# A change to a kernel

A Trainium2 kernel in Tile. Each change is traced through the code before it is run; then its result is given, and at the end why.

## The inputs

From the reference program:

~~~python
D_MODEL = 2048
BATCH = 1
SEQ = 512
DEPTH = 1
N_MIXERS = 4
PLE_DIM = 256
EPS = 1e-6
BLOCK = 128
SWA_HEADS = 32
SWA_KV_HEADS = 4
SWA_HEAD_DIM = 64
SWA_GROUP = SWA_HEADS // SWA_KV_HEADS
SWA_WIDTH = SWA_HEADS * SWA_HEAD_DIM
SWA_KV_WIDTH = SWA_KV_HEADS * SWA_HEAD_DIM
WINDOW = 128
REL_BUCKETS = 32
REL_MAX_DIST = 128
CONV_WIDTH = D_MODEL
CONV_TAPS = 3
SSM_WIDTH = D_MODEL
SSM_GROUP = 16
SSM_STATE = 64
SSM_GROUPS = SSM_WIDTH // SSM_GROUP
DT_MIN = 1e-3
DT_MAX = 1e-1
FOX_HEADS = 32
FOX_HEAD_DIM = 64
FOX_WIDTH = FOX_HEADS * FOX_HEAD_DIM
kernel_name = 'hybrid_swa_conv_s5_fox_trunk'
~~~

The reference program's inputs, by name, type and shape:

~~~text
x: float32 [1, 512, 2048]
p: float32 [1, 1, 512, 256]
norm_g: float32 [1, 2048]
final_g: float32 [2048]
rel_bias: float32 [32, 32]
swa_w_in: float32 [1, 2048, 4608]
swa_w_out: float32 [1, 2048, 2048]
swa_sinks: float32 [1, 32]
conv_w_in: float32 [0, 2048, 8192]
conv_kernel: float32 [0, 3, 2048]
conv_w_out: float32 [0, 2048, 2048]
ssm_w_in: float32 [0, 2048, 4096]
ssm_lam_re: float32 [0, 128, 64]
ssm_lam_im: float32 [0, 128, 64]
ssm_log_dt: float32 [0, 128]
ssm_b_re: float32 [0, 128, 64, 16]
ssm_b_im: float32 [0, 128, 64, 16]
ssm_c_re: float32 [0, 128, 16, 64]
ssm_c_im: float32 [0, 128, 16, 64]
ssm_d: float32 [0, 2048]
ssm_w_glu: float32 [0, 2048, 4096]
ssm_b_glu: float32 [0, 4096]
ssm_w_out: float32 [0, 2048, 2048]
fox_w_in: float32 [0, 2048, 8192]
fox_w_fg: float32 [0, 2048, 32]
fox_b_fg: float32 [0, 32]
fox_w_out: float32 [0, 2048, 2048]
ple_proj: float32 [1, 256, 2048]
ple_norm: float32 [1, 2048]
ple_gate: float32 [1, 2048, 2048]
~~~

## The kernel

This version passes the check below. Parts that the changes do not touch are left out, as marked.

~~~python
from contextlib import ExitStack
from functools import partial as partial_of
import numpy as np
import concourse.bass as bass
import concourse.tile as tile
from concourse import mybir
from concourse._compat import with_exitstack
F32 = mybir.dt.float32
F32R = mybir.dt.float32r
AF = mybir.ActivationFunctionType
ALU = mybir.AluOpType
AX = mybir.AxisListType
PSUM = bass.MemoryType.PSUM
D = 2048
S = 512
P = 128
KC = D // P
NB = S // P
HEADS = 32
KVH = 4
HD = 64
PAIRS = HEADS // 2
TWOS = PAIRS // 2
HB = P // 2
UNITS = S // HB
QB = P // 4
KEYS = P + QB
BUCKETS = 32
MAX_DIST = 128
WINDOW = 128
PLE = 256
EPS = 1e-6
MASKED = -3.0e38
TOEP = 384
WARM = 24
XW = S + 1 + 768
def bucket_of(dist):
    exact = BUCKETS // 2
    d = np.maximum(dist, 1).astype(np.float32)
    large = exact + (
        np.log(d / exact) / np.log(MAX_DIST / exact) * (BUCKETS - exact)
    ).astype(np.int32)
    large = np.minimum(large, BUCKETS - 1)
    return np.where(dist < exact, dist, large).astype(np.int32)
@with_exitstack
def trunk_kernel(ctx: ExitStack, tc: tile.TileContext, a: dict):
    nc = tc.nc
    def pool(name, bufs=1, **kw):
        return ctx.enter_context(tc.tile_pool(name=name, bufs=bufs, **kw))
# ... lines 50 to 53 left out
    others = {"s": banks_s.enter_context(tc.tile_pool(name="psum_s", bufs=2, space=PSUM))}
    pn = const.tile([P, KC], F32, name="pn")
# ... lines 56 to 59 left out
    more = mid.enter_context(tc.tile_pool(name="more", bufs=KC // 2))
    def quarter(name):
        return whole.tile([P, 4, S], F32, tag="quarter", name=name)
    def bank(name, tag):
        return others.get(tag, psum).tile([P, 512], F32, tag=tag, name=name)
    WE = 1024
    class Weights:
        def __init__(self, ahead):
            self.srcs, self.ahead, self.raw, self.made = [], ahead, [], []
            self.todo, self.asked, self.apart = [], 0, False
        def add(self, src):
            self.srcs.append(src)
        def load(self, upto):
            for i in range(len(self.raw), upto):
                self.raw.append(wpool.tile([P, WE], F32, tag="wraw", name=f"wraw{i}"))
                nc.sync.dma_start(self.raw[i], self.srcs[i])
        def _make(self, i):
            self.load(min(i + 2, len(self.srcs)))
            raw = self.raw[i]
            hi = wpool.tile([P, WE], F32R, tag="whi", name=f"whi{i}")
            lo = wpool.tile([P, WE], F32R, tag="wlo", name=f"wlo{i}")
            nc.scalar.copy(hi, raw)
            nc.vector.tensor_sub(lo, raw, hi.bitcast(F32))
            self.made.append(tuple(t.rearrange("p (k c) -> p k c", k=8) for t in (hi, lo)))
        def get(self, i):
            while self.asked <= min(i + self.ahead, len(self.srcs) - 1):
                self.todo.append(partial_of(self._make, self.asked))
                self.asked += 1
            while self.todo and not (self.apart and i < len(self.made)):
                self.todo.pop(0)()
            return self.made[i]
    W = Weights(ahead=2)
    def mm3(ps, sh, sl, mh, ml, first, last, more=False):
        nc.tensor.matmul(ps, sh, mh, start=first, stop=False, skip_group_check=more)
        nc.tensor.matmul(ps, sh, ml, start=False, stop=False, skip_group_check=more)
        nc.tensor.matmul(ps, sl, mh, start=False, stop=last, skip_group_check=more)
    sinkb = const.tile([P, TWOS], F32, name="sinkb")
    warm = const.tile([P, 1], F32, tag="one", name="warm")
# ... lines 98 to 113 left out
    rstd1 = const.tile([P, NB], F32, name="rstd1")
    ssq1 = const.tile([P, NB], F32, tag="sums", name="ssq1")
    def run(gen):
        for _ in gen:
            pass
    def rsqrt_mean(out, ssq, n, nm):
        w = out.shape[-1]
        of = nm if w == 1 else "r"
        ms, rt, y, t = (
            const.tile([P, 1 if w == 1 else NB], F32, tag=f"{v}_{of}", name=f"{v}_{nm}")[:, :w]
# ... lines 124 to 144 left out
    kvq = mid.enter_context(tc.tile_pool(name="kvq", bufs=1))
    rb = kvq.tile([P, S], F32, name="rb")
    pre = ExitStack()
    start_pool = pre.enter_context(tc.tile_pool(name="start", bufs=3))
    front = ExitStack()
    for k in range(KC):
# ... lines 151 to 156 left out
        both = start_pool.tile([P, 2 * 768], F32R, tag="w0s", name=f"w0s{k}")
        high_at, low_at = {512: 0, 0: 256, 256: 512}, {256: 768, 0: 1024, 512: 1280}
        def part_of(at, c, n=256):
            return both[:, at[c] : at[c] + n]
        def two_of(at):
            return both[:, min(at[0], at[256]) : max(at[0], at[256]) + 256].rearrange("p (n c) -> p n c", n=2)
        half = S // 2
        xw = start_pool.tile([P, XW], F32, tag="xw", name=f"xw{k}")
# ... lines 165 to 171 left out
        h = room.tile([P, S], F32R, tag="ah", name=f"xh{k}")
        l = room.tile([P, S], F32R, tag="al", name=f"xl{k}")
        h2, l2 = (v.rearrange("p (n c) -> p n c", n=2) for v in (h, l))
        def high(n=slice(0, 2)):
            nc.scalar.mul(h2[:, n], xr[:, n], g1)
        def low(n=slice(0, 2)):
            nc.vector.scalar_tensor_tensor(
                out=l2[:, n], in0=xr[:, n], scalar=g1, in1=h2[:, n].bitcast(F32), op0=ALU.mult, op1=ALU.subtract
            )
        def weights(c, n, cast):
            src = xw[:, w_at[c] : w_at[c] + n]
            to, rest = part_of(high_at, c, n), part_of(low_at, c) if n == 256 else two_of(low_at)[:, ::-1]
            cast(to, src)
            if n > 256:
                src, to = src.rearrange("p (n c) -> p n c", n=2), two_of(high_at)
            nc.vector.tensor_sub(rest, src, to.bitcast(F32))
        if k == 0:
            first, second = slice(0, 1), slice(1, 2)
# ... lines 190 to 251 left out
    Q = {}
    def evac_q(c, ps, to=None):
        to = ps if to is None else to
        d, u = divmod(c, 2)
        if u == 0:
            Q[d] = kvq.tile([P, S // QB, 4, QB], F32R, tag="q", name=f"q{d}", bufs=2)
        halves = slice(0, 64), slice(64, 128)
        def scaled():
            nc.vector.scalar_tensor_tensor(out=to, in0=ps, scalar=HD ** -0.5, in1=rb, op0=ALU.mult, op1=ALU.mult)
        def split(low):
            for e in range(2):
                src = to[halves[e]].rearrange("p (s q) -> p s q", q=QB)
                hi, lo = Q[d][halves[e], :, 2 * u + e], Q[d][halves[1 - e], :, 2 * u + e]
                if low:
                    nc.vector.tensor_sub(lo, src, hi.bitcast(F32))
                else:
                    nc.scalar.copy(hi, src)
# ... lines 269 to 279 left out
    both_kt = kvq.tile([P, 2, S], F32, name="kt")
    kt = [both_kt[:, t] for t in range(2)]
    K = {}
    def make_key(h):
        t, e = divmod(h, 2)
        k = K[h] = kvq.tile([P, S // QB, 2, QB], F32R, tag="k", name=f"k{h}", bufs=2)
        same = slice(64 * e, 64 * e + 64)
        def part(low):
            src = kt[t][same].rearrange("p (j k) -> p j k", k=QB)
            for o in (slice(0, 64), slice(64, 128)):
                if low:
                    nc.vector.tensor_sub(k[o, :, 1], src, k[same, :, 0].bitcast(F32))
                else:
                    nc.scalar.copy(k[o, :, 0], src)
        return partial_of(part, False), partial_of(part, True)
    heads = lambda v: v.rearrange("p (h d) -> p h d", h=KVH)
    V = [kvq.tile([P, KVH, 2, HD], F32R, name=f"V{t}") for t in range(NB)]
    def split(dst, v):
        return (
            lambda: nc.scalar.copy(dst[:, :, 0, :], heads(v)),
            lambda: nc.vector.tensor_sub(dst[:, :, 1, :], heads(v), dst[:, :, 0, :].bitcast(F32)),
        )
# ... lines 302 to 329 left out
    spsum = mid.enter_context(tc.tile_pool(name="psum_w", bufs=1, space=PSUM))
    operands = mid.enter_context(tc.tile_pool(name="operands", bufs=1, reuse_waits="tile"))
    apool = mid.enter_context(tc.tile_pool(name="attn", bufs=1, reuse_waits="tile"))
    U, T, PT, O, gates, biases = {}, {}, {}, {}, {}, {}
    DV = operands.tile([P, NB - 1, 2, KVH * 2 * HD], F32R, name="DV")
    twice = operands.tile([P, KVH * 2 * HD], F32R, name="twice")
    def spread_first():
        src = V[0][:HB].rearrange("p h l d -> p (h l d)").bitcast(F32)
        for o in range(2):
            nc.sync.dma_start(twice[HB * o : HB * o + HB].bitcast(F32), src)
    diffs = {}
    def make_diff(n):
        if n == 1:
            diffs["all"] = quarter("diffs").rearrange("p k t -> p (k t)")
        w = KVH * HD
        v = values[0] if n == 3 else diffs["all"][:, 3 * S + (n - 1) * w : 3 * S + n * w]
        lower, upper = slice(0, HB), slice(HB, P)
        nc.gpsimd.tensor_sub(v[lower], values[n][lower], values[n - 1][lower])
        nc.gpsimd.tensor_sub(v[upper], values[n - 1][upper], values[n][upper])
        dst = diffs["all"][:, (n - 1) * S : n * S].bitcast(F32R)
        diffs[n] = split(dst.rearrange("p (h l d) -> p h l d", h=KVH, l=2), v)
    def spread_diff(n):
        src = diffs["all"][:, (n - 1) * S : n * S]
        for b in range(2):
            for o in range(2):
                nc.sync.dma_start(DV[HB * o : HB * o + HB, n - 1, b].bitcast(F32), src[HB * b : HB * b + HB])
    def first_chores(i, step):
        if step == 0 and i < NB - 1:
            make_diff(i + 1)
        if step == 0 and i == 1:
            spread_first()
        if step and 1 <= i < NB:
            diffs[i][step - 1]()
        if step == 2 and 1 <= i - 1 < NB:
            spread_diff(i - 1)
        if step and 1 <= i - 2 < NB:
            split(V[i - 2], values[i - 2])[step - 1]()
    def load_bias(d):
        biases[d] = apool.tile([P, KEYS], F32, tag="bias", name=f"bias{d}", bufs=2)
        for h in range(4):
            src = bass.AP(
                tensor=tdram.tensor, offset=tdram.offset + (4 * d + h) * TOEP + P - QB, ap=[[1, QB], [1, KEYS]]
            )
            nc.sync.dma_start(biases[d][QB * h : QB * h + QB], src)
    def scores(i):
# ... lines 375 to 378 left out
        s_ps = spsum.tile([P, 2, S], F32, tag="w", name=f"s{i}")
# ... lines 380 to 384 left out
        W = KEYS + 2
        t = apool.tile([P, 2, W], F32, tag="t", name=f"t{i}", bufs=3)
        at = t[:, 0, 0:1]
        def two(of, stride, n):
            return bass.AP(tensor=at.tensor, offset=at.offset + of, ap=[at.ap[0], [stride, 2], [1, n]])
        def by_block(out, u, n):
            of = s_ps[:, u, : 2 * n].rearrange("p (j l k) -> p l j k", l=2, k=QB)
            return out.rearrange("p (j k) -> p j k", k=QB), of[:, 0], of[:, 1]
# ... lines 393 to 419 left out
        sm = apool.tile([P, 24], F32, tag="sm", name=f"sm{i}", bufs=4)
# ... lines 421 to 432 left out
        if not v:
            T[a] = operands.tile([P, 512], F32, tag="turned", name=f"turned{a}", bufs=2)
        to = T[a].rearrange("p (j v u q) -> p v u j q", j=4, v=2, u=2)[:, v]
        for u in range(2):
            out, src = to[:, u], pr[u].rearrange("p (j q) -> p j q", q=QB)
            if g == 0:
                out = to[:, 1, 2 * u : 2 * u + 2]
            if late and (g + u) % 2:
                out, src = (w.rearrange("p (x y) q -> p x y q", x=2) for w in (out, src))
# ... lines 442 to 444 left out
    def within(v, a):
        return v[:, :, QB if a % (UNITS // 2) == 0 else 0 :]
    def send(a):
        apart_of[a] = tc.dram_tile([P, 512], F32, name=f"turned_of{a}")
        nc.scalar.dma_start(*(within(v.rearrange("p (j x) -> p j x", j=4), a) for v in (apart_of[a], T.pop(a))))
    def fetch(a):
        back[a] = operands.tile([P, 512], F32, tag="back", name=f"back{a}", bufs=2)
        src = apart_of.pop(a).rearrange("(h k) (j x) -> j k h x", h=4, j=4)
        for j in range(4):
            to = back[a][QB * j : QB * j + QB].rearrange("p (h x) -> p h x", h=4)
            nc.sync.dma_start(within(to, a), within(src[j], a))
    def turn(i):
        g = i % UNITS
        a, v = divmod(i, 2)
        src = back[a].rearrange("p (h v x) -> p v h x", h=4, v=2)[:, v]
        r = operands.tile([P, 2, 256], F32R, tag="r", name=f"r{i}", bufs=2)
# ... lines 461 to 475 left out
        if g >= 2:
            own = operands.tile([P, 2, 256], F32R, tag="own", name=f"own{i}", bufs=2)
# ... lines 478 to 485 left out
        yield
        if own is not None:
            here, there = slice(HB, P), slice(0, HB)
            if g % 2 == 0:
                here, there = there, here
            nc.scalar.copy(own[there, 0], own[here, 1].bitcast(F32))
    def weigh(i):
# ... lines 493 to 496 left out
        if g == 0:
            U[d] = both_kt if d == 6 else apool.tile([P, 2, S], F32, tag="u", name=f"u{d}", bufs=2)
# ... lines 499 to 505 left out
        for low in range(2 if g else 0):
            nc.tensor.matmul(out, first, r[:, low], start=low == 0, stop=own is None and low == 1)
        if own is not None:
            nc.tensor.matmul(
                out, DV[:, n - 1, b, kv * 2 * HD : (kv + 1) * 2 * HD], own[:, 0], start=False, stop=True
            )
        yield
        if b:
            dst = U[d][:, :, n * P : (n + 1) * P].rearrange("p u (b q) -> p b u q", b=2)
            lower, upper = slice(0, 64), slice(64, 128)
            tmp = apool.tile([P, 2, 2, HB], F32, tag="tmp", name=f"tmp_{i}", bufs=1)
# ... lines 517 to 527 left out
    def gate_value(c):
        src = gates[c // 4][:, c % 4, :]
        nc.vector.scalar_tensor_tensor(
            out=src, in0=src, scalar=0.5, in1=U[c // 2][:, c % 2], op0=ALU.mult, op1=ALU.mult
        )
    def open_gate(c, ps):
        x = gates[c // 4][:, c % 4, :]
        def opened():
            nc.vector.scalar_tensor_tensor(out=x, in0=ps, scalar=1.0, in1=x, op0=ALU.add, op1=ALU.mult)
            open_gates.add(c)
            if c in weighed:
                idle.append(partial_of(gate_value, c))
        return (
            lambda: nc.vector.tensor_mul(x, ps, rb),
            lambda: nc.scalar.activation(ps, x, AF.Tanh, scale=0.5),
            opened,
        )
    def blk(t):
        return slice(t * P, (t + 1) * P)
    rooms = []
    ORDER_OUT, ORDER_PLE = (1, 7, 6, 5, 3, 2, 4), (1, 7, 2, 6, 5, 3, 4)
    summed, copies, adds = {}, [], []
    def block(nm, r, c, jj, m):
        r = r if nm == "w_out" else 3 - r
        return a[nm][2 * (c - 1) + jj, 4 * (r - 1) + m]
    SUMS = [("w_out", 7), ("w_out", 5), ("w_out", 6), ("w_out", 4), ("ple_gate", 7), ("ple_gate", 5)]
    BASE = {7: (1, 2), 5: (1, 1), 6: 7, 4: 6}
    MORE = {7: (2, 2), 5: (1, 2), 6: (1, 1), 4: (2, 1)}
    for nm, p in SUMS:
        for jj in range(2):
            for m in range(4):
                t = summed[nm, p, jj, m] = tc.dram_tile([P, WE], F32, name=f"{nm}_{p}_{jj}_{m}")
                copies.append((t, block(nm, *BASE[p], jj, m) if p in (7, 5) else summed[nm, BASE[p], jj, m]))
                adds.append((t, block(nm, *MORE[p], jj, m)))
    for m in range(4):
        summed["ple_gate", 6, 1, m] = tc.dram_tile([P, WE], F32, name=f"ple_gate_6_1_{m}")
    SUM_STEPS = 2 * len(copies) + 6
    SUMS_EARLY = 16
    def sum_weights(i):
        if i % 2 == 0 and i // 2 < len(copies):
            nc.sync.dma_start(*copies[i // 2])
        elif i % 2 == 1 and 0 <= i // 2 - 3 < len(adds):
            nc.gpsimd.dma_start(*adds[i // 2 - 3], accum_op=ALU.add, max_dma_last_dim=8192)
    class Pieces:
        def __init__(self):
            self.specs, self.base, self.made, self.grown, self.due = [], {}, {}, {}, []
        def add(self, kind, srcs, key=None):
            self.specs.append((kind, srcs, key))
        def _prepare(self, i):
# ... lines 577 to 583 left out
            else:
                if kind == "seed":
                    t = self.grown[key] = rooms[0].tile([P, WE], F32, tag="grown", name=f"grown{i}", bufs=8)
                else:
                    self.raws += 1
                    if far_from <= i < far_to:
                        t = rooms[0].tile([P, WE], F32, tag="grown", name=f"braw{i}", bufs=8)
                    elif rooms and i >= far_to and self.raws % 4 == 0:
                        t = rooms[0].tile([P, WE], F32, tag="fourth", name=f"braw{i}")
                    else:
                        t = wpool.tile([P, WE], F32, tag="wraw", name=f"braw{i}")
                nc.sync.dma_start(t, src)
            self.base[i] = t
        def _split(self, i):
            raw = self.base.pop(i)
            hi = wpool.tile([P, WE], F32R, tag="whi", name=f"bhi{i}")
            lo = wpool.tile([P, WE], F32R, tag="wlo", name=f"blo{i}")
            n = raw.shape[-1]
            nc.scalar.copy(hi[:, :n], raw)
            nc.vector.tensor_sub(lo[:, :n], raw, hi[:, :n].bitcast(F32))
            self.made[i] = tuple([t[:, :512], t[:, 512:]] for t in (hi, lo))
        def split_last(self, k, hi, lo):
            i = len(self.specs) - 8 + k
            raw = self.base.pop(i)
            nc.scalar.copy(hi, raw)
            nc.vector.tensor_sub(lo, raw, hi.bitcast(F32))
            self.made[i] = tuple([t[:, :512], t[:, 512:]] for t in (hi, lo))
        done = raws = 0
        def ahead(self, i):
            last = len(self.specs) - 9
            for n in range(max(i, 0), min(i + 6, last) + 1):
                kind = self.specs[n][0]
                if n not in self.base and n >= self.done and kind not in ("grow", "again", "emb") and (kind == "seed" or n <= i + (5 if far_from <= n < far_to else 4 if i >= far_to else 3)):
                    self._prepare(n)
            first = at_ple[ORDER_PLE[0], 0][0] - 4
            if first <= i < first + 4 and seeds[i - first] not in self.base:
                self._prepare(seeds[i - first])
            while self.done <= min(i + 2, last):
                self._split(self.done)
                self.done += 1
        def get(self, i):
            self.ahead(i)
            key = self.specs[i][2]
            if key is not None:
                n = next((n for n in range(i + 1, len(self.specs)) if self.specs[n][2] == key), None)
                if n is not None:
                    self.due.append((i + (2 if self.specs[i][0] == "seed" else 3), n))
                    self.due.sort()
            while self.due and self.due[0][0] <= i:
                self._prepare(self.due.pop(0)[1])
            return self.made.pop(i)
    B = Pieces()
    def add_stage(nm, order):
        at = {}
        for p in order:
            for jj in range(2):
                at[p, jj] = []
                for m in range(4):
                    at[p, jj].append(len(B.specs))
                    if (nm, p, jj, m) in summed:
                        src = summed[nm, p, jj, m]
                    else:
                        src = block(nm, *{1: (1, 1), 2: (2, 1), 3: (2, 2), 6: (1, 1), 4: (2, 1)}[p], jj, m)
                    growing = () if nm == "w_out" else (7, 6, 4)
                    kind = "one" if p not in growing else "seed" if p == growing[0] else "grow"
                    if kind == "grow" and (nm, p, jj, m) in summed:
                        kind = "again"
                    B.add(kind, src, (nm, jj, m) if p in growing else None)
                    if nm == "w_out" and (p, jj, m) in EMBED_AT:
                        at.setdefault("embed", []).append(len(B.specs))
                        B.add("emb", None)
        return at
    EMBEDS = {
        (6, 1): [(1, 1)], (5, 0): [(5, 0)], (5, 1): [(5, 1)], (3, 0): [(3, 0)], (3, 1): [(3, 1)],
    }
    EMBED_AT = [
# ... lines 660 to 665 left out
    class Forms:
        def __init__(self, quarters, nm):
            self.q, self.nm, self.made = quarters, nm, {}
        def steps(self, p):
            self.made[p] = []
            for h in range(2):
                a11, a21, a12, a22 = (
                    self.q[v][:, :, c : c + 256] if v in self.q else None for v in (h, 2 + h) for c in (0, 256)
                )
                src, sub = {
                    1: (a11, None), 7: (a11, (a21, a11)), 6: (a11, (a22, a11)),
                    5: (a21, (a21, a22)), 3: (a11, (a12, a11)), 4: (a22, None), 2: (a12, None),
                }[p]
                if sub:
                    nc.vector.tensor_sub(src, *sub)
                    yield
                for n in range(2):
                    v = src[:, 2 * n : 2 * n + 2]
                    fh = acts.tile([P, 2, 256], F32R, tag="ah", name=f"fh{self.nm}{p}_{h}{n}")
                    fl = acts.tile([P, 2, 256], F32R, tag="al", name=f"fl{self.nm}{p}_{h}{n}")
                    if p == 1:
                        nc.scalar.mul(fh, v, -1.0)
                        nc.vector.scalar_tensor_tensor(
                            out=fl, in0=v, scalar=-1.0, in1=fh.bitcast(F32), op0=ALU.mult, op1=ALU.subtract
                        )
                    else:
                        nc.scalar.copy(fh, v)
                        nc.vector.tensor_sub(fl, v, fh.bitcast(F32))
                    self.made[p].append((fh, fl))
                    yield
    out_forms = Forms(gates, "o")
    first_form = out_forms.steps(1)
    def projections():
        parts = {}
        for m, (kind, c) in enumerate(kinds):
            while any(v in chores for v in parts.get(m - 2, ())):
                chores.pop(0)()
            ps = bank(f"{kind}ps{c}", "p")
            for k in range(KC):
                if m == len(kinds) - 1 and k % 8 == 0:
                    B.ahead(k // 8 - 2)
                if m == len(kinds) - 1 and 2 <= k:
                    next(first_form, None)
                wh, wl = W.get(2 * m + k // 8)
                mm3(ps, wh[:, k % 8, :], wl[:, k % 8, :], xh[k], xl[k], k == 0, k == KC - 1)
                if k == KC - 1:
                    if kind == "g" and c % 4 == 0:
                        gates[c // 4] = quarter(f"gate{c // 4}")
                    parts[m] = (evac_q if kind == "q" else open_gate)(c, ps)
                    chores.extend(parts[m])
                yield
    proj = projections()
    load_bias(0)
    W.apart = True
    for n in range(KC):
        next(proj)
        if n % 4 == 3 and W.todo:
            W.todo.pop(0)()
    blocks = TWOS * UNITS
    def sums_in(i):
        if i == 0:
            return range(0, SUMS_EARLY, 2)
        if i < 4:
            return range(4 * i + 3, min(4 * i + 7, SUMS_EARLY), 2)
        n, of = SUM_STEPS - SUMS_EARLY, blocks
        return range(SUMS_EARLY + (i - 4) * n // of, SUMS_EARLY + (i - 3) * n // of)
    left = KC * (len(kinds) - 1)
    def some(of, n=1):
        for _ in range(min(n, len(of))):
            of.pop(0)()
    softmax = iter(())
    total = left
    turned = iter(())
    for i in range(blocks + 7):
        before, softmax = softmax, scores(i) if i < blocks else iter(())
        value = weigh(i - 7) if 7 <= i else iter(())
        next(value, None)
        next(softmax, None)
        next(turned, None)
        next(before, None)
        next(softmax, None)
        first_chores(i, 0)
        if i in (6, 20, 36):
            idle.extend(make_key(1 + i // 16))
        share = total * (i + 1) // (blocks + 6) - total * i // (blocks + 6) if i < blocks + 6 else 0
        left -= share
        for n in range(max(share, 6)):
            if n < share:
                next(proj)
            if n == 4 and i % 2 == 0 and 2 <= i <= blocks:
                send(i // 2 - 1)
            if n == 2 and i % 2 == 0 and 4 <= i <= blocks + 2:
                fetch(i // 2 - 2)
            if n == 2:
                next(turned, None)
            if n == 1:
                next(before, None)
            if n == 2:
                next(value, None)
            if n == 0:
                some(W.todo)
            if n in (0, 4):
                first_chores(i, 1 + n // 4)
                some(chores or idle)
            if n == 2 and len(chores) > 1:
                some(chores)
            if n == 3:
                next(softmax, None)
            if n == 5:
                next(softmax, None)
            if n == 2:
                turned = turn(i - 5) if 5 <= i < blocks + 5 else iter(())
                next(turned, None)
        if i < blocks + 4:
            for n in sums_in(i):
                sum_weights(n)
    for _ in proj:
        pass
    while chores or idle:
        some(chores or idle)
    during.close()
    mid.close()
    others["s"] = pool("psum_s2", space=PSUM, bufs=2, reuse_waits="tile")
    late = pool("late", reuse_waits="tile")
    rooms.append(late)
    x1s = late.tile([P, 4, NB, 512], F32, name="x1s")
    x1 = [x1s[:, j] for j in range(4)]
    ssq2 = const.tile([P, NB, 4], F32, name="ssq2")
    ssq3 = const.tile([P, NB, 5], F32, name="ssq3")
    chain = {}
    def banks(p, jj, nm):
        if p in (6, 5, 3):
            return chain[jj]
        tag = "sp"[jj] if p not in (7, 2) else "to"[jj] if nm == "o" else "o" if p == 2 else "t"
        ps = [bank(f"{nm}{p}_{jj}_{tb}", tag) for tb in range(2)]
        if p == 1:
            chain[jj] = ps
        return ps
    later = []
    def some_later(parts):
        for _ in range(-(-len(later) // parts)):
            later.pop(0)()
    def unit(p, jj, at, forms, todo, between=lambda m, ps: None):
        ps = banks(p, jj, forms.nm)
        f = forms.made[p]
        first = p not in (6, 5, 3)
        for m in range(4):
            bh, bl = B.get(at[p, jj][m])
            for kk in range(2):
                k = 2 * m + kk
                fh, fl = f[m]
                for tb in range(2):
                    mm3(ps[tb], fh[:, kk, blk(tb)], fl[:, kk, blk(tb)], bh[kk], bl[kk], first and k == 0, k == 7, not first)
            some_later(4 - m)
            todo()
            between(m, ps)
        return ps
    def load_x(j, queue):
        queue.dma_start(x1[j], a["x"].rearrange("(t p) d -> p t d", p=P)[:, :, j * 512 : (j + 1) * 512])
    def partial(nm):
        return late.tile([P, 2, 2, 512], F32, tag="partial", name=nm, bufs=3)
    s1, s2, s7 = partial("s1"), partial("s2"), partial("s7")
    squares_due = []
    root_due = None
    soon = {}
    ROOT_AT = (6, 0, 2), (6, 1, 0)
    def squares(t, j):
        nc.scalar.activation(s2[:, 1, t % 2], x1[j][:, t, :], AF.Square, accum_out=ssq2[:, t, j : j + 1])
    hT, swapped = {}, {}
    SQ = P // 4
    apart, gathered = {}, {}
    def turn_blocks(j, th):
        room = {(2, 1): s2, (0, 1): s1}.get((j, th))
        if room is not None:
            t = room[:, 0].rearrange("p n c -> p (n c)")
        else:
            t = late.tile([P, WE], F32, tag="e", name=f"blocks{j}_{th}", bufs=2)
        to = t.rearrange("p (a k t q) -> p t k a q", a=4, k=4, t=2)
        for tb in range(2):
            assert not missing[j, 2 * th + tb]
            src = x1[j][:, 2 * th + tb, :].rearrange("p (k a q) -> p k a q", k=4, a=4)
            nc.vector.transpose(to[:, tb], src)
        apart[j, th] = tc.dram_tile([P, WE], F32, name=f"apart{j}_{th}")
        nc.gpsimd.dma_start(apart[j, th], t)
    def gather_blocks(j, th):
        src = apart[j, th].rearrange("(b i) (a x) -> a i b x", b=4, a=4)
        room = s1[:, j % 2] if not th else s7[:, 0 if j == 1 else j % 2] if j != 0 else s2[:, 0]
        to = gathered[j, th] = room.rearrange("p n c -> p (n c)")
        for quad in range(4):
            nc.gpsimd.dma_start(to[SQ * quad : SQ * quad + SQ].rearrange("p (b x) -> p b x", b=4), src[quad])
    def scale_turned(j, th):
        if j not in hT:
            hT[j] = swapped[(j + 2) % 4] = quarter(f"hT{j}")
        src = gathered[j, th].rearrange("p (b k t q) -> p k b t q", b=4, k=4, t=2)
        for n in range(4):
            to = hT[j][:, n, th * 256 : th * 256 + 256].rearrange("p (t b q) -> p b t q", t=2, b=4)
            nc.scalar.mul(to, src[:, n], pn[:, 4 * j + n : 4 * j + n + 1])
    turns_at = {
        (2, 0, 0): [(turn_blocks, 2, 0)], (2, 0, 1): [(turn_blocks, 3, 0)],
        (2, 0, 2): [(gather_blocks, 2, 0), (turn_blocks, 2, 1)], (2, 0, 3): [(gather_blocks, 3, 0), (turn_blocks, 3, 1)],
        (2, 1, 0): [(gather_blocks, 2, 1)], (2, 1, 1): [(scale_turned, 2, 0), (gather_blocks, 3, 1)],
        (2, 1, 2): [(scale_turned, 3, 0)],
        (4, 0, 0): [(turn_blocks, 0, 0), (scale_turned, 2, 1)], (4, 0, 1): [(scale_turned, 3, 1)],
        (4, 0, 2): [(gather_blocks, 0, 0), (turn_blocks, 1, 0)], (4, 1, 0): [(gather_blocks, 1, 0)],
        (1, 0, 0): [(scale_turned, 0, 0), (turn_blocks, 0, 1)],
        (1, 0, 1): [(gather_blocks, 0, 1), (turn_blocks, 1, 1)],
        (1, 0, 2): [(gather_blocks, 1, 1), (scale_turned, 1, 0)],
        (1, 1, 2): [(scale_turned, 0, 1)], (7, 0, 1): [(scale_turned, 1, 1)],
    }
    def turns_due(at):
        for part, j, th in turns_at.get(at, ()):
            part(j, th)
    ple_forms = Forms(swapped, "g")
    ple_first = ple_forms.steps(1)
    missing = {(j, t): {(0, 0): 2, (1, 0): 3, (0, 1): 1, (1, 1): 2}[t // 2, j // 2] for j in range(4) for t in range(NB)}
    def add_to_x(j, t, sign, ps):
        xt = x1[j][:, t, :]
        if sign > 0:
            nc.vector.tensor_add(xt, ps, xt)
        else:
            nc.vector.tensor_sub(xt, xt, ps)
        missing[j, t] -= 1
        if not missing[j, t]:
            if j >= 2 and t >= 2:
                squares(t, j)
            else:
                squares_due.append(partial_of(squares, t, j))
    embeds = {
        (c, jj): tc.dram_tile([P, 2, 512], F32, name=f"embeds{c}_{jj}") for c in (1, 5, 3, 4) for jj in range(2)
    }
    class Embedding:
        def __init__(self, at):
            self.at, self.done = at, 0
            flat = lambda v: v.rearrange("p a b c -> p (a b c)")
            v1, v7 = flat(s1), flat(s7)
            self.b1, self.b4, self.b5 = v7[:, :512], v7[:, 512:WE], v7[:, WE:]
            self.b2, self.b3 = v1[:, :WE], v1[:, WE:]
            self.p = s2[:, 0]
            self.forms, self.X, self.temp = {}, {}, {}
            self.next = 0
        def src(self, r, c, jj):
            return a["ple_proj"][(r - 1) * P : r * P, (2 * (c - 1) + jj) * 512 : (2 * (c - 1) + jj + 1) * 512]
        def left(self):
            self.left_of = late.tile([P, 2, 512], F32, tag="spare", name="left_of")
        def prepare(self, step):
            b1, b4, b5 = self.b1, self.b4, self.b5
            (b20, b21), (b30, b31) = ((v[:, :512], v[:, 512:]) for v in (self.b2, self.b3))
            b50, b51 = b5[:, :512], b5[:, 512:]
            load = nc.sync.dma_start
            add = partial_of(nc.gpsimd.dma_start, accum_op=ALU.add)
            src = self.src
            if step == "p":
                load(self.p, a["pT"])
            elif step == "forms":
                self.make_forms()
            elif step == "load0":
                load(b4, src(1, 2, 0))
                load(b31, src(2, 2, 0))
                load(b1, src(1, 1, 0))
                load(b20, src(2, 1, 0))
            elif step == "sums0":
                load(b50, src(2, 1, 0))
                load(b51, src(1, 1, 1))
                nc.vector.tensor_add(b30, b4, b31)
                nc.vector.tensor_add(b21, b30, b1)
                add(b4, src(1, 1, 0))
                add(b50, b21)
                B.base.update(zip(self.at, (b1, self.b2, self.b3, b4, b5)))
            elif step == "load1":
                load(b1, src(1, 2, 1))
            elif step == "load2":
                load(b20, src(2, 1, 1))
            elif step == "load3":
                load(b31, src(2, 2, 1))
            elif step == "sums1":
                load(b4, src(2, 1, 1))
                nc.vector.tensor_add(b30, b1, b31)
                nc.vector.tensor_add(b21, b30, b51)
                add(b1, src(1, 1, 1))
                add(b4, b21)
                B.base.update(zip(self.at[5:], (self.b2, self.b3, b1, b4)))
        def make_forms(self):
            r = self.p
            high, low = (late.tile([P, WE], F32R, tag="e", name=f"p_{v}", bufs=2) for v in ("high", "low"))
            rest = late.tile([P, D], F32R, tag="fg", name="p_rest")
            (a11, a21), (a12, a22) = ((r[:, k, :256], r[:, k, 256:]) for k in range(2))
            at = {
                1: (rest[:, WE : WE + 256], rest[:, WE + 256 : WE + 512]),
                24: (high[:, :512], low[:, :512]), 75: (high[:, 512:], low[:, 512:]), 63: (rest[:, :512], rest[:, 512:WE]),
            }
            self.forms[1] = at[1]
            for q in (24, 75, 63):
                for n in range(2):
                    self.forms[q // 10 if n == 0 else q % 10] = tuple(v[:, n * 256 : n * 256 + 256] for v in at[q])
            def split(q, v):
                fh, fl = at[q]
                nc.scalar.copy(fh, v)
                nc.vector.tensor_sub(fl, v, fh.bitcast(F32))
            fh, fl = at[1]
            nc.scalar.mul(fh, a11, -1.0)
            nc.vector.scalar_tensor_tensor(
                out=fl, in0=a11, scalar=-1.0, in1=fh.bitcast(F32), op0=ALU.mult, op1=ALU.subtract
            )
            split(24, r[:, 1])
            nc.vector.tensor_sub(a11, a21, a11)
            nc.vector.tensor_sub(a21, a21, a22)
            split(75, r[:, 0])
            nc.vector.tensor_sub(a11, a22, a11)
            nc.vector.tensor_sub(a21, a12, a11)
            split(63, r[:, 0])
        def times(self, q, piece, half, banks, first=False):
            fh, fl = self.forms[q]
            (bh, bl) = (v[half] for v in piece)
            for tb in range(2):
                mm3(banks[tb], fh[:, blk(tb)], fl[:, blk(tb)], bh, bl, first, True, True)
        def bank_pair(self, name, tag):
            return [bank(f"{name}{self.done}_{tb}", tag) for tb in range(2)]
        def room(self, c):
            return late.tile([P, 2, 512], F32, tag="grown", name=f"made{c}_{self.done}", bufs=8)
        def keep(self, c, jj, fill, to=None):
            to = self.room(c) if to is None else to
            for tb in range(2):
                fill(to[:, tb], tb)
            nc.gpsimd.dma_start(embeds[c, jj], to)
        def slot(self):
            k = self.done
            jj = 0 if k < 5 else 1
            piece = B.get(self.at[k])
            if k == 0:
                self.left()
            if k in (4, 8):
                self.times(4, piece, 0, self.Z)
                self.keep(4, jj if k == 8 else 0, lambda to, tb: nc.scalar.copy(to, self.Z[tb]))
            if k in (0, 4):
                self.X = self.bank_pair("eX", "t")
# ... lines 1001 to 1004 left out
            elif k in (1, 5):
                self.times(2, piece, 0, self.O)
                self.times(6, piece, 1, self.X)
                self.keep(1, jj, lambda to, tb: nc.scalar.copy(to, self.O[tb]))
                self.Y = self.bank_pair("eY", "o")
                for tb in range(2):
# ... lines 1011 to 1019 left out
            elif k in (3, 7):
                self.W = self.bank_pair("eW", "o")
                self.times(5, piece, 0, self.W, True)
                self.keep(5, jj, lambda to, tb: nc.vector.tensor_add(to, self.W[tb], self.left_of[:, tb]))
                self.keep(3, jj, lambda to, tb: nc.vector.tensor_add(to, self.W[tb], to), self.upper)
                self.Z = self.bank_pair("eZ", "o")
                for tb in range(2):
# ... lines 1027 to 1033 left out
    def add_y(p, jj, tb, ps):
        c11, c12, c21, c22 = ((2 * v + jj, 2 * u + tb) for u in range(2) for v in range(2))
        whither = {
            1: [(c11, -1)], 2: [(c11, 1)], 7: [(c22, 1), (c21, -1)], 6: [(c21, -1)], 5: [(c22, 1)], 3: [(c12, 1)],
            4: [(c21, 1)],
        }[p]
        for (j, t), sign in whither:
            add_to_x(j, t, sign, ps)
# ... lines 1042 to 1049 left out
    for n, p in enumerate(ORDER_OUT):
# ... lines 1051 to 1057 left out
        for jj in range(2):
            later.extend(held.pop(waiting.get((p, jj)), ()))
            calls = iter(range(4))
            def between(m, ps):
                if (p, jj, m) in EMBED_AT:
                    embedding.slot()
            def todo():
                step = next(calls)
                part = x_at.get((p, jj, step))
                if part is not None:
                    load_x(part, nc.sync)
                if (p, jj, step) in sum_copies:
# ... lines 1070 to 1076 left out
                part = embed_steps.get((p, jj, step))
                if part is not None:
                    embedding.prepare(part)
                next(nxt, None)
# ... lines 1081 to 1097 left out
    power = const.tile([P, NB], F32, name="power")
    nc.gpsimd.memset(power, -0.5)
    def power_of_mean(out, ssq, nm):
        w = out.shape[-1]
        ms = const.tile([P, NB], F32, tag="ms_r", name=f"ms_{nm}")[:, :w]
        nc.vector.tensor_scalar(ms, ssq, 1.0 / D, EPS, op0=ALU.mult, op1=ALU.add)
        yield
        nc.gpsimd.tensor_tensor(out, ms, power[:, :w], op=ALU.pow)
    rstd2 = const.tile([P, NB], F32, name="rstd2")
    ss2 = const.tile([P, NB], F32, tag="sums", name="ss2")
    done = {t: 0 for t in range(NB)}
    embed_of = {}
    def load_embeds(c, jj):
        t = embed_of[c, jj] = late.tile([P, 2, 512], F32, tag="e", name=f"e{c}_{jj}", bufs=2)
        nc.sync.dma_start(t, embeds[c, jj])
    def embeds_for(of, which):
        return {t: embed_of[of, which][:, t % 2] for t in ((2, 3) if of == 5 else (0, 1))}
    embed_loads = {
        (6, 0, 3): (1, 0), (6, 1, 1): (1, 1), (5, 0, 1): (5, 0), (5, 1, 1): (5, 1), (3, 0, 1): (3, 0), (3, 1, 1): (3, 1),
        (3, 1, 3): (4, 0),
    }
    def gated(t, j, zin, z, e, c=slice(0, 512), share=1.0):
        n = done[t]
        done[t] += 1
        xt = x1[j][:, t, c]
        nc.scalar.activation(z, zin, AF.Sigmoid, scale=rstd2[:, t : t + 1])
        yield
        nc.vector.tensor_mul(z, e[:, c], z)
        if (t >= 2) == (j >= 2) or (t, j) in ((0, 2), (1, 2), (2, 0)):
            if t < 2 and j < 2:
                yield
            nc.gpsimd.dma_start(xt, z, accum_op=ALU.add)
        else:
            nc.vector.tensor_add(xt, xt, z)
        yield
        if (t, j) == (3, 1) and share != 1.0:
            flat = x1s.rearrange("p j t c -> p (j t c)")
            at = (NB + 3) * 512
            xt = flat[:, at + c.start : at + c.stop + 1]
            nc.vector.scalar_tensor_tensor(
                out=s2[:, 1, 1, c.start - 1 : c.stop], in0=xt, scalar=share, in1=xt, op0=ALU.mult, op1=ALU.mult,
                accum_out=ssq3[:, t, n : n + 1],
            )
        else:
            nc.scalar.activation(z, xt, AF.Square, accum_out=ssq3[:, t, n : n + 1])
    def gain(j):
        return fg[:, j * 512 : (j + 1) * 512]
    def by_gain(t, j):
        nc.vector.tensor_mul(x1[j][:, t, :], x1[j][:, t, :], gain(j))
    def store(t, j):
        nc.sync.dma_start(a["out"][t * P : (t + 1) * P, j * 512 : (j + 1) * 512], x1[j][:, t, :])
    def row(t, j, yn):
        xt = x1[j][:, t, :]
        nc.vector.scalar_tensor_tensor(out=xt, in0=xt, scalar=yn, in1=gain(j), op0=ALU.mult, op1=ALU.mult)
    def gate(p, jj, ps, e):
        zs = []
        for tb in range(2):
            v1, v2, v7 = s1[:, jj, tb], s2[:, jj, tb], s7[:, jj, tb]
            if p == 1:
                nc.scalar.mul(v1, ps[tb], -1.0)
            elif p == 7:
                (nc.vector.tensor_copy if tb else nc.scalar.copy)(v7, ps[tb])
            elif p == 2:
                nc.vector.tensor_add(v1, ps[tb], v1)
            elif p == 6:
                nc.vector.tensor_add(v2, ps[tb], v7)
            elif p == 5:
                nc.vector.tensor_add(v7, ps[tb], v7)
                zs.append((2 + tb, 2 + jj, v7, v7))
            elif p == 3:
                zs.append((tb, 2 + jj, ps[tb], v1))
            else:
                zs.append((tb, jj, v1, v1))
        return [gated(*z, e[z[0]]) for z in zs]
    def gate_later(*v):
        zs = gate(*v)
        steps = [[partial_of(next, z, None) for z in zs] for _ in range(4 if v[0] == "sum" else 3)]
        if v[0] in (5, 3, "sum"):
            moved.append(steps.pop())
        if v[0] == "sum":
            moves.extend(steps.pop())
        if v[:2] == (5, 0):
            steps.insert(0, [lambda: None])
        later[:0] = [step for of in steps for step in of]
    moved, moves = [], []
    rooms4 = {}
    early = {(3, 0, 0): 0, (3, 0, 2): 1, (3, 0, 3): 2, (3, 1, 0): 3, (3, 1, 1): 4, (3, 1, 2): 5, (3, 1, 3): 6}
    lower, upper = slice(0, 288), slice(288, 512)
    opened = {}
    def open_bank(jj, tb, tag, c=slice(0, 512)):
        ps = opened[jj, tb, c.start] = bank(f"open{jj}_{tb}_{c.start}", tag)
        nc.scalar.mul(ps[:, c], s2[:, jj, tb, c], -1.0)
    opens = {
        (3, 1, 0): (0, 0, "t"), (3, 1, 1): (1, 0, "t"), (3, 1, 2): (0, 1, "o"), (3, 1, 3): (1, 1, "o", lower),
    }
    def split_last(k):
        if k % 2 == 0:
            rooms4[k // 2] = quarter(f"last{k}").rearrange("p k t -> p (k t)").bitcast(F32R)
        tag = {"tag": "grown", "bufs": 8} if k else {"tag": "spare"}
        lo = late.tile([P, WE], F32R, name=f"low{k}", **tag)
        B.split_last(k, rooms4[k // 2][:, k % 2 * WE : (k % 2 + 1) * WE], lo)
    for n, p in enumerate(ORDER_PLE[:-1]):
        if n == 1:
            last_out.close()
            ctx.enter_context(
                tc.manual_schedule(
                    engines={getattr(mybir.EngineType, v) for v in ("PE", "SP", "DVE", "Activation", "Pool")}
                )
            )
        nxt = soon.pop(ORDER_PLE[n + 1]) if ORDER_PLE[n + 1] in soon else ple_forms.steps(ORDER_PLE[n + 1])
        for jj in range(2):
            calls = iter(range(4))
            def todo():
                nonlocal root_due, fg
                step = next(calls)
                k = early.get((p, jj, step))
                if (p, jj, step) in embed_loads:
                    load_embeds(*embed_loads[p, jj, step])
                if (p, jj, step) == (5, 0, 2):
                    assert len(moves) == 4
                    while moves:
                        moves.pop(0)()
                if (p, jj, step) == (5, 0, 3):
                    for square in moved.pop(0):
                        square()
                if (p, jj, step) == (3, 1, 0):
                    fg = late.tile([P, D], F32, tag="fg", name="fg")
                    nc.sync.dma_start(fg, a["final_g"].partition_broadcast(P))
                if p in (1, 7):
                    turns_due((p, jj, step))
                if (p, jj) == (1, 0):
                    return
                if (p, jj, step) != (7, 0, 0):
                    next(nxt, None)
                if p == 1:
                    next(nxt, None)
                if (p, jj, step) == ROOT_AT[0]:
                    assert not squares_due
                    nc.vector.tensor_reduce(ss2, ssq2, axis=AX.X, op=ALU.add)
                    root_due = power_of_mean(rstd2, ss2, "r2")
                    next(root_due)
                if (p, jj, step) == ROOT_AT[1]:
                    run(root_due)
                if (p, jj, step) == (1, 1, 3):
                    soon[6] = ple_forms.steps(6)
                    next(soon[6])
                if squares_due and (p == 1 and step in (0, 3) or (p, jj) in ((7, 1), (6, 0))):
                    squares_due.pop(0)()
                if (p, jj, step) == (7, 1, 1):
                    nc.scalar.activation(ss2[:, :1], power[:, :1], AF.Sigmoid)
                if k is not None:
                    split_last(k)
                if (p, jj, step) in opens:
                    open_bank(*opens[p, jj, step])
            def between(m, ps):
                if (p, m) == (7, 3):
                    gate(p, jj, ps, None)
                if (p, jj, m) == (6, 1, 1):
                    later.append(partial_of(gate_later, "sum", 0, None, embeds_for(1, 0)))
            ps = unit(p, jj, at_ple, ple_forms, todo, between)
            last_two, held_e = (p, jj) == (3, 1), {}
            if not (p == 7 or last_two):
                later.insert(0, partial_of(gate_later, p, jj, ps, held_e))
            for of, which in EMBEDS.get((p, jj), ()):
                e = embeds_for(of, which)
                held_e.update(e)
                if of == 1:
                    later.insert(1, partial_of(gate_later, "sum", which, None, dict(e)))
                    held_e.clear()
            if p == 5:
                while moved:
                    later.extend(moved.pop(0))
        run(nxt)
    while later:
        later.pop(0)()
    f = ple_forms.made[4]
    def block(jj, tb, c=slice(0, 512), share=1.0):
        ps = opened[jj, tb, c.start]
        for k in range(8):
            fh, fl = f[k // 2]
            bh, bl = B.made[at_ple[4, jj][k // 2]]
            mm3(
                ps[:, c], fh[:, k % 2, blk(tb)], fl[:, k % 2, blk(tb)], bh[k % 2][:, c], bl[k % 2][:, c],
                False, k == 7, True,
            )
        return gated(2 + tb, jj, ps[:, c], s2[:, jj, tb, c], embed_of[4, jj][:, tb], c, share)
    split_last(7)
    open_bank(1, 1, "s", upper)
    two = gate(3, 1, ps, e)
    for _ in range(2):
        for g in two:
            next(g)
    load_embeds(4, 1)
    for step in moved.pop(0):
        step()
    yn2 = const.tile([P, 3], F32, name="yn2")
    ssum = const.tile([P, 3], F32, name="ssum")
    nc.gpsimd.memset(power[:, 3:], 0.5)
    def rows_by_gain(t):
        for j in (2, 3):
            row(t, j, yn2[:, t : t + 1])
            store(t, j)
    def rows_by_root(t, js):
        for j in js:
            nc.scalar.mul(x1[j][:, t, :], x1[j][:, t, :], yn2[:, t : t + 1])
            store(t, j)
    run(two[0])
    by_gain(0, 0)
    first = block(0, 0)
    next(first)
    next(first)
    run(two[1])
    for step in moved.pop(0):
        step()
    assert not moved
    for t, j in ((1, 0), (0, 1), (1, 1)):
        by_gain(t, j)
    nc.vector.tensor_reduce(ssum[:, :2], ssq3[:, :2, :4], axis=AX.X, op=ALU.add)
    root = power_of_mean(yn2[:, :2], ssum[:, :2], "r3")
    next(root)
    run(root)
    for j in (2, 3):
        by_gain(2, j)
    g = block(1, 0)
    next(g)
    rows_by_gain(0)
    next(g)
    rows_by_root(0, range(2))
    rows_by_gain(1)
    run(first)
    run(g)
    rows_by_root(1, range(2))
    nc.vector.tensor_reduce(ssum[:, 2:], ssq3[:, 2, :4], axis=AX.X, op=ALU.add)
    root = power_of_mean(yn2[:, 2:], ssum[:, 2:], "r4")
    next(root)
    run(root)
    for j in (2, 3):
        by_gain(3, j)
    for j in range(2):
        row(2, j, yn2[:, 2:])
        store(2, j)
    g = block(0, 1)
    next(g)
    next(g)
    rows_by_root(2, (2, 3))
    run(g)
    base, yn = (const.tile([P, 1], F32, name=f"{v}_3") for v in ("base", "yn"))
    g = block(1, 1, lower)
    next(g)
    next(g)
    by_gain(3, 0)
    run(g)
    n = done[3]
    last = block(1, 1, upper, 1.0 / D)
    next(last)
    nc.vector.tensor_reduce(base, ssq3[:, 3, :n], axis=AX.X, op=ALU.add)
    nc.vector.tensor_scalar_add(base, base, EPS * D)
    nc.gpsimd.tensor_tensor(x1[2][:, 0, 0:1], base, power[:, 3:], op=ALU.pow)
    nc.vector.tensor_mul(x1[1][:, 3, lower], x1[1][:, 3, lower], gain(1)[:, lower])
    n += 1
    next(last)
    run(last)
    nc.gpsimd.tensor_tensor(yn, ssq3[:, 3, n - 1 : n], power[:, :1], op=ALU.pow)
    def scaled(x):
        nc.vector.tensor_scalar_mul(x, x, yn)
    xs = [x1[j][:, 3, :] for j in range(4)]
    def scaled_by_gain(x, c):
        nc.vector.scalar_tensor_tensor(out=x, in0=x, scalar=yn, in1=gain(1)[:, c], op0=ALU.mult, op1=ALU.mult)
    scaled(xs[0])
# ... lines 1367 to 1407 left out
def kernel(**inputs):
# ... lines 1409 to 1412 left out
    for name, v in laid_out(inputs).items():
        arrays[f"in_{name}"] = v
        aps[name] = nc.dram_tensor(f"in_{name}", v.shape, mybir.dt.from_np(v.dtype), kind="ExternalInput").ap()
    aps["out"] = nc.dram_tensor("out_0", (S, D), F32, kind="ExternalOutput").ap()
# ... lines 1417 to 1421 left out
~~~

## The check

Each version is built for the chip and then run in the instruction-level simulator with its race detector on. The run must end, and the outputs must be finite and agree with the reference within bounds. A version can fail by a data race, a semaphore race, a deadlock, NaN or inf, wrong values, a read of memory that it has not written, or a refusal by the build. The simulator fills memory that was never written with NaN and refuses most reads of bytes that still belong to an earlier tile. Tile gives a tile its slot at its first write; tiles of one tag take their slots in the order in which the code first writes them, while other ready work may be reordered; a deadlock over slots is found when the kernel is built.

## Change 1, to the kernel above

~~~diff
--- before.py
+++ after.py
@@ -796,7 +796,7 @@
     def banks(p, jj, nm):
         if p in (6, 5, 3):
             return chain[jj]
-        tag = "sp"[jj] if p not in (7, 2) else "to"[jj] if nm == "o" else "o" if p == 2 else "t"
+        tag = "sp"[jj] if p not in (7, 2) else "to"[jj] if nm == "o" else "ot"[jj] if p == 2 else "t"
         ps = [bank(f"{nm}{p}_{jj}_{tb}", tag) for tb in range(2)]
         if p == 1:
             chain[jj] = ps
@@ -870,7 +870,7 @@
         (1, 0, 0): [(scale_turned, 0, 0), (turn_blocks, 0, 1)],
         (1, 0, 1): [(gather_blocks, 0, 1), (turn_blocks, 1, 1)],
         (1, 0, 2): [(gather_blocks, 1, 1), (scale_turned, 1, 0)],
-        (1, 1, 2): [(scale_turned, 0, 1)], (7, 0, 1): [(scale_turned, 1, 1)],
+        (7, 0, 1): [(scale_turned, 0, 1)], (7, 0, 2): [(scale_turned, 1, 1)],
     }
     def turns_due(at):
         for part, j, th in turns_at.get(at, ()):
~~~

### Trace

1. Hunk 1, `banks`: in the "g" stage, product 2 takes PSUM tag `"ot"[jj]`, so jj=0 stays on "o" and jj=1 moves from "o" to "t"; shapes are unchanged. Hunk 2, `turns_at`: `scale_turned(0, 1)` moves from (1,1,2) to (7,0,1), and `scale_turned(1, 1)` from (7,0,1) to (7,0,2). They write columns 256:512 of `hT[0]` and `hT[1]` from `gathered` (rooms `s2[:, 0]` and `s7[:, 0]`).

2. Hunk 1, slots. `ORDER_PLE` is 1, 7, 2, 6, 5, 3, 4. Unit (7,1) takes two "t" banks, read by `gate(7, 1, ...)` in `between` at m=3, where `(nc.vector.tensor_copy if tb else nc.scalar.copy)(v7, ps[tb])` evacuates both. Unit (2,1) then asks for two "t" tiles. Could it wait on something issued later? The evacuation is emitted before the first matmul of (2,0), so the waits point backwards.

3. Next users of "t": `opens` at (3,1,0) and (3,1,1). The banks of (2,1) are read by `nc.vector.tensor_add(v1, ps[tb], v1)` from `gate_later`, inserted in `later` after unit (2,1) and drained in unit (6,0), since `some_later(4 - m)` empties the list by m=3. Products 6, 5 and 3 use `chain`. The "o" banks of (2,0) are drained in (2,1). Order and accumulation flags survive: product 2 starts with `first` true and fills its own banks. Hunk 1 closes.

4. Hunk 2, source lifetimes. `gathered[0, 1]` is in `s2[:, 0]`, `gathered[1, 1]` in `s7[:, 0]`. Is either overwritten before the later reads? `s7[:, 0]` is written by `gate(7, 0)` at m=3, after `todo()` of step 3; the read is now at step 2, so Tile orders that write behind it. `s2[:, 0]` is next written by `gate(6, 0, ...)`, much later. The sources hold.

5. Hunk 2, readers of the destinations. `hT[j] = swapped[(j + 2) % 4]`, so `swapped[2]` is `hT[0]`, `swapped[3]` is `hT[1]`, `swapped[0]` is `hT[2]` and `swapped[1]` is `hT[3]`. In `Forms.steps`, for h=0: a11, a21 are the two column halves of `q[0]`; a12, a22 are columns 0:256 and 256:512 of `q[2]`, hence of `hT[0]`.

6. Which products use a22? Product 1 uses a11; product 7 uses a21 and a11; product 2 uses a12; product 6 is `(a11, (a22, a11))`. Is product 6 prepared only after unit 7? The code answers: at (1,1,3), `soon[6] = ple_forms.steps(6)` and `next(soon[6])`. The first trip of that generator has h=0 and runs `nc.vector.tensor_sub(src, *sub)` up to its first yield, which reads a22 = `hT[0][:, :, 256:512]`.

7. Does steps(7) end first, so that the call is really meant there? Its generator has 3 yields per h, 6 in all; (1,1,0) to (1,1,3) call `next(nxt, None)` twice each, so it is exhausted by (1,1,3). The subtraction of product 6 is therefore emitted in unit (1,1), step 3.

8. Who writes `hT[0][:, :, 256:512]` before that? `scale_turned(0, 0)` at (1,0,0) creates the tile and writes columns 0:256 only (`th * 256 : th * 256 + 256`). The other half comes solely from `scale_turned(0, 1)`, formerly at (1,1,2), one step ahead of the read. It now comes at (7,0,1), a unit later. `turns_due` at (1,1,2) finds no entry.

9. Can scheduling put the write first? Dependencies are taken from the order in which the code issues accesses; the read precedes the write, giving only a write-after-read edge. The read therefore meets columns of a "quarter" slot that this tile never wrote, which are either an earlier quarter tile's bytes or never-written memory.

10. `scale_turned(1, 1)` at (7,0,2): a22 for h=1 is read only when `soon[6]` continues, popped as `nxt` for n=2, during unit 2. Product 2, prepared in unit 7, reads columns 0:256 of `hT[1]`, written at (1,0,2). That move is harmless.

11. Weighing: the retagging and the second move close. The first move leaves a read of `hT[0][:, :, 256:512]` before its only writer, certain on every schedule. The forecast is a refused read of unwritten or earlier-tile bytes; NaN or wrong values would be only later consequences.

Verdict before the run: it reads memory that it has not written, or goes out of bounds (chance of passing: 3 in 100).

### Result

The version read memory that it had not written, or went out of bounds.

~~~text
RuntimeError: Attempt to read data for sbuf tensor hT0_6649 (id: 935) accessed memory that's potentially conflicting with
  - gate2_4169 (line 62, id: 534)
~~~

## Why change 1 failed

Another version passed the same check. Against the failing version:

~~~diff
--- before.py
+++ after.py
@@ -1238,7 +1238,7 @@
                     next(root_due)
                 if (p, jj, step) == ROOT_AT[1]:
                     run(root_due)
-                if (p, jj, step) == (1, 1, 3):
+                if (p, jj, step) == (7, 1, 0):
                     soon[6] = ple_forms.steps(6)
                     next(soon[6])
                 if squares_due and (p == 1 and step in (0, 3) or (p, jj) in ((7, 1), (6, 0))):
~~~

In the code, `scale_turned(0, 1)` is the only writer of `hT[0][:, :, 256:512]`; `scale_turned(0, 0)` fills columns 0:256. The change moves the second call from (1, 1, 2) to (7, 0, 1).

The reader stays at (1, 1, 3), where `next(soon[6])` runs the first step of product 6 for h=0: `nc.vector.tensor_sub(src, *sub)` with `6: (a11, (a22, a11))`. Because `swapped[(j + 2) % 4]` maps `hT[0]` to index 2, a22 is that unwritten half. So the read is issued before its only write. `hT0` is a "quarter" tile, and the message names `gate2`, another "quarter" tile, as owner of the bytes still there. The message does not name the instruction; the version that passed moves only the start of this generator, so its first step, this subtraction, is the reader.

The repair, `(p, jj, step) == (7, 1, 0)`, issues that first step after (7, 0, 1), so Tile tracks a true read after the write. That is a cure. The passing kernel had the write at (1, 1, 2), one step ahead.

The rule comes from Tile (issue order sets the dependency) and the message. A chip would be harmed: a later write cannot correct the subtraction in place, so product 6 and, through `a11`, product 3 would use old gate data (not run).

The trace in hindsight. The forecast was right. Step 6 decided it, by finding that `next(soon[6])` runs the subtraction at once and reads a22; steps 8 and 9 add that the sole writer now comes later. Recounted: 3 yields for each of 2 halves make 6, and two calls in each of four steps make 8, so steps(7) is exhausted at (1, 1, 3). The result settles step 9's alternative: the bytes belonged to `gate2`, not to untouched memory. The version that passed differs only at the `soon[6]` trigger, so with that trigger the retagging and both moved calls pass the check; steps 3 and 10 had already cleared the retagging and the move of `scale_turned(1, 1)`.

To carry over. When a call that fills part of a tile is moved later, look for generators advanced early by `next(...)`: their first step may read that part at the point where they are started, well before the unit that uses the result.
